# A change to a kernel

A Trainium2 kernel in raw Bass. Each change is traced through the code before it is run; then its result is given, and at the end why.

## The inputs

From the reference program:

~~~python
D_MODEL = 1024
BATCH = 1
SEQ = 512
DEPTH = 2
N_MEM = 256
EPS = 1e-6
POOL_WINDOWS = (2, 4, 8, 16)
POOL_MAX_W = max(POOL_WINDOWS)
POOL_GROUPS = len(POOL_WINDOWS)
POOL_WIDTH = D_MODEL // 2
POOL_GROUP_DIM = POOL_WIDTH // POOL_GROUPS
SGU_WIDTH = D_MODEL // 2
SGU_GROUPS = 4
SGU_GROUP_DIM = SGU_WIDTH // SGU_GROUPS
SGU_CHUNK = 128
EVEN_IN = POOL_WIDTH + 2 * SGU_WIDTH
DIL_HEADS = 8
DIL_HEAD_DIM = 64
DIL_WIDTH = DIL_HEADS * DIL_HEAD_DIM
DIL_PAIRS = ((128, 1), (512, 4), (2048, 16))
DIL_BLOCK = 128
ROPE_THETA = 500000.0
ROPE_DIM = DIL_HEAD_DIM // 4
RET_HEADS = 4
RET_HEAD_DIM = 128
RET_WIDTH = RET_HEADS * RET_HEAD_DIM
RET_CHUNK = 128
RET_THETA = 10000.0
ODD_SIZES = (DIL_WIDTH, DIL_WIDTH, DIL_WIDTH, RET_WIDTH, RET_WIDTH, RET_WIDTH, RET_WIDTH)
ODD_IN = sum(ODD_SIZES)
XATTN_HEADS = 4
XATTN_HEAD_DIM = D_MODEL // XATTN_HEADS
D_FF = -(-8 * D_MODEL // (3 * 256)) * 256
N_EVEN = (DEPTH + 1) // 2
N_ODD = DEPTH // 2
_drawn_inputs = setup_inputs
def setup_inputs(seed: int = 0) -> dict:
    key = jax.random.key(seed)
    ks = iter(jax.random.split(key, 32))
    f32 = jnp.float32
    def normal(shape, fan_in):
        return jax.random.normal(next(ks), shape, f32) * (fan_in ** -0.5)
    def gain(shape):
        return 1.0 + 0.02 * jax.random.normal(next(ks), shape, f32)
    return {
        "x": jax.random.normal(next(ks), (BATCH, SEQ, D_MODEL), f32),
        "mem": jax.random.normal(next(ks), (BATCH, N_MEM, D_MODEL), f32),
        "even_mix_norm": gain((N_EVEN, D_MODEL)),
        "even_w_in": normal((N_EVEN, D_MODEL, EVEN_IN), D_MODEL),
        "pool_w": normal((N_EVEN, POOL_GROUPS, POOL_GROUP_DIM, POOL_GROUP_DIM), POOL_GROUP_DIM),
        "pool_scale": gain((N_EVEN, POOL_WIDTH)),
        "sgu_norm": gain((N_EVEN, SGU_WIDTH)),
        "sgu_w": normal((N_EVEN, SGU_GROUPS, SGU_CHUNK, SGU_CHUNK), SGU_CHUNK),
        "sgu_b": gain((N_EVEN, SGU_GROUPS, SGU_CHUNK)),
        "even_w_out": normal((N_EVEN, POOL_WIDTH + SGU_WIDTH, D_MODEL), POOL_WIDTH + SGU_WIDTH),
        "odd_mix_norm": gain((N_ODD, D_MODEL)),
        "odd_w_in": normal((N_ODD, D_MODEL, ODD_IN), D_MODEL),
        "odd_w_out": normal((N_ODD, DIL_WIDTH + RET_WIDTH, D_MODEL), DIL_WIDTH + RET_WIDTH),
        "xattn_norm": gain((DEPTH, D_MODEL)),
        "mem_norm": gain((DEPTH, D_MODEL)),
        "xattn_wq": normal((DEPTH, D_MODEL, D_MODEL), D_MODEL),
        "xattn_wkv": normal((DEPTH, D_MODEL, 2 * D_MODEL), D_MODEL),
        "xattn_wo": normal((DEPTH, D_MODEL, D_MODEL), D_MODEL),
        "ffn_norm": gain((DEPTH, D_MODEL)),
        "ffn_w_gate_up": normal((DEPTH, D_MODEL, 2 * D_FF), D_MODEL),
        "ffn_w_down": normal((DEPTH, D_FF, D_MODEL), D_FF),
        "final_norm": gain((D_MODEL,)),
    }
def setup_inputs(seed=0):
    import zlib
    import numpy as np
    out = dict(_drawn_inputs(seed))
    spreads = {}
    factors = {'even_mix_norm': 3.057,
     'pool_scale': 4.463,
     'sgu_norm': 8.0,
     'sgu_b': 6.559,
     'odd_mix_norm': 4.555,
     'xattn_norm': 8.0,
     'mem_norm': 8.0,
     'ffn_norm': 3.24,
     'final_norm': 2.754}
    for name, (base, spread) in spreads.items():
        noise = np.random.default_rng([zlib.crc32(name.encode()), seed]).standard_normal(out[name].shape)
        drawn = base * np.exp(spread * noise) if base else spread * noise
        out[name] = __import__('jax').numpy.asarray(drawn.astype(out[name].dtype))
    for name, factor in factors.items():
        out[name] = (out[name] * factor).astype(out[name].dtype)
    return out
~~~

## The kernel

This version passes the check below. Parts that the changes do not touch are left out, as marked.

~~~python
from contextlib import ExitStack
import numpy as np
import concourse.bass as bass
from concourse import mybir
F32 = mybir.dt.float32
F32R = mybir.dt.float32r
ACT = mybir.ActivationFunctionType
ALU = mybir.AluOpType
AX = mybir.AxisListType
P = 128
D = 1024
S = 512
M = 256
KT = D // P
TT = S // P
MT = M // P
DFF = 2816
FT = DFF // P
EPS = 1e-6
LAYERS = 2
# ... lines 21 to 25 left out
DIL_H, RET_H, X_H = 8, 4, 4
DH = 64
# ... lines 28 to 34 stand in the diff
U_KV = 2 * KT
U_X = 2 * KT
F_DN, F_END = 2 * FT, 2 * FT + 3 * KT
# ... lines 38 to 45 left out
A_Q, A_XO, A_O, A_X = 0, 8, 16, 24
A_DN, A_F = 2 * PLAIN, 2 * PLAIN + KT
KV_ACC = (0, A_KV + A_MIX0 + A_X + A_F + B_MIX1)
MIX_ACC = (A_KV, KV_ACC[1] - B_MIX1)
X_ACC = (A_KV + A_MIX0, KV_ACC[1] + A_KV)
F_ACC = tuple(a + A_X for a in X_ACC)
STEP_B = {1: 0, 7: 1, 6: 2, 2: 3, 4: 4, 5: 5, 3: 6}
def pair_steps():
    steps = [(0, 1), (0, 7)]
    for q in range(PAIRS):
        if q + 1 < PAIRS:
            steps += [(q, 6), (q, 2), (q, 4), (q, 5), (q + 1, 1), (q + 1, 7), (q, 3)]
        else:
            steps += [(q, 6), (q, 2), (q, 5), (q, 4), (q, 3)]
# ... lines 60 to 68 stand in the diff
    def add(name, s):
        at[name] = len(who)
        who.extend(s)
    add("mem row", "v")
    add(("row", 0), "v")
    for layer in range(LAYERS):
# ... lines 75 to 91 left out
        add(("mean", 3 * layer + 1), "v")
        add(("row", 3 * layer + 1), "v")
        for name, h in X_ORDER:
# ... lines 95 to 104 stand in the diff
BLOCK = {0: (0, 512), 1: (512, 384), 3: (896, 128), 2: (1024, 256)}
ROWS = {0: (0, 128), 1: (128, 256), 2: (384, 384), 3: (768, 512)}
def program(nc, d):
    who, aux_at = aux_plan()
    with ExitStack() as ctx:
        def sem(name):
            return ctx.enter_context(nc.semaphore(name))
        def fixed(name, shape, dt=F32):
            return ctx.enter_context(nc.sbuf_tensor(name, shape, dt))
        base = (nc.sbuf_base + 31) // 32 * 32
        fixed("arena", [P, 136 * 256])
        def at(name, kib, shape, dt=F32):
            return nc.alloc_sbuf_tensor_at(name, shape, dt, offset=int(base + kib * 1024))
        act_f = at("act_f", 0, [P, FT, S])
# ... lines 119 to 121 left out
        uf_hi = at("uf_hi", 32, [P, KT, S], F32R)
        uf_lo = at("uf_lo", 48, [P, KT, S], F32R)
# ... lines 124 to 169 left out
        dpt = at("dpt", 120, [P, 2, 1280])
# ... lines 171 to 177 stand in the diff
        w_lo = fixed("w_lo", [P, RING, UW], F32R)
        memT = fixed("memT", [P, KT, M])
        tmp = fixed("tmp", [P, 4, S])
        copy_1, copy_u, copy_7 = tmp[:, 2, 0:S // 2], tmp[:, 2, S // 2:S], tmp[:, 3, 0:S // 2]
        junk = tmp[:, 0:2, :].rearrange("p a b -> p (a b)")
        fin_g = memT[:, 0:KT // 2, :].rearrange("p a b -> p (a b)")
        warm = fixed("warm", [P, 1])
        warm_w = at("warm_w", 126, [P, P])
        sqsum = fixed("sqsum", [P, S])
        rstd_row = fixed("rstd_row", [P, S])
        rstd_mrow = fixed("rstd_mrow", [P, M])
        ident = fixed("ident", [P, P])
        vecs = fixed("vecs", [P, C_ALL])
# ... lines 191 to 199 left out
        rstd_tok = fixed("rstd_tok", [P, TT])
# ... lines 201 to 212 left out
        auxs = [ctx.enter_context(nc.psum_tensor(f"aux{i}", [P, 512], F32)) for i in range(4)]
# ... lines 214 to 218 left out
        acc_drained = sem("acc_drained")
        aux_done = sem("aux_done")
        aux_free_v = sem("aux_free_v")
# ... lines 222 to 237 left out
        sq_ready = sem("sq_ready")
        sq_added = sem("sq_added")
        uhi_ready = sem("uhi_ready")
        u_ready = sem("u_ready")
        var_ready = sem("var_ready")
        rstd_ready = sem("rstd_ready")
# ... lines 244 to 259 left out
        prod_ready = sem("prod_ready")
# ... lines 261 to 269 left out
        product_done = sem("product_done")
        copied = sem("copied")
        quarter_ready = sem("quarter_ready")
# ... lines 273 to 290 left out
        out_ready_v = sem("out_ready_v")
        out_ready_a = sem("out_ready_a")
        out_in = sem("out_in")
        def lin(c, i, k):
            return c if i is None else i * k + c
        def aux_free(eng, t):
            if t >= 4:
                w = who[t - 4]
                eng.wait_ge(aux_free_v if w == "v" else aux_free_a, who[:t - 3].count(w))
        def slot_free(eng, n, i=None):
            ends, count = used[n]
# ... lines 302 to 305 left out
        ROUND = {0: 1, 1: 3, 2: 4, 3: 5, 4: 6, 5: 7, 6: 8}
# ... lines 307 to 325 left out
        def freed_v(t):
            return who[:t + 1].count("v")
        def freed_a(t):
            return who[:t + 1].count("a")
        def product_at(layer, q, m):
            return len(STEP_AT) * layer + STEP_AT[q, m]
# ... lines 332 to 338 stand in the diff
            return F_UNIT[layer] + 2 * PLAIN + 2 * q
# ... lines 340 to 352 left out
        def half(e):
            return slice(e * (S // 2), (e + 1) * (S // 2))
        used, mid = [], [0]
        def rows_used(t, tiles, per=1):
# ... lines 357 to 374 left out
        for layer in range(LAYERS):
# ... lines 376 to 401 left out
        def _(sp):
            def mem_part(q):
                sp.dma_start(memT[:, 2 * q:2 * q + 2, :], d["mem_t"][:, 2 * q:2 * q + 2, :]).then_inc(mem_in[q + 1], 16)
            def half_unit(j, e):
                c = slice(e * (UW // 2), (e + 1) * (UW // 2))
                sp.dma_start(raw[:, j, c], d["weights"][j, :, c]).then_inc(raw_in[j] if e else first_in[j], 16)
            for j in range(2):
                sp.dma_start(memT[:, j:j + 1, :], d["mem_t"][:, j:j + 1, :]).then_inc(mem_in[j], 16)
# ... lines 410 to 417 left out
            sp.dma_start(raw[:, 3, :], d["weights"][3]).then_inc(raw_in[3], 16)
            with sp.Fori(1, UNITS // RING) as i:
                for j in range(RING):
# ... lines 421 to 430 stand in the diff
                if n >= UNITS:
                    return
                s = n % RING
                act.wait_ge(raw_in[s], lin(16 * (n // RING + 1), i, 16))
                if n >= RING:
                    slot_free(act, n - RING, i)
                act.activation(w_hi[:, s, :], raw[:, s, :], ACT.Copy).then_inc(hi_ready, 1)
            def residual(norm, j, gcol, t):
                act.wait_ge(acc_drained, t + 1)
                dst = sqsum[:, :] if j == 0 else tmp[:, j % 2, :]
                if j >= 3:
                    act.wait_ge(sq_added, (KT - 1) * (norm - 1) + j - 2)
                act.activation(dst, hT[:, j, :], ACT.Square).then_inc(sq_ready, 1)
                if gcol is not None:
                    dst = uf_hi if norm in (2, 5) else u_hi
                    act.activation(dst[:, j, :], hT[:, j, :], ACT.Copy, scale=vecs[:, gcol + j:gcol + j + 1])\
                        .then_inc(uhi_ready, 1)
            def mem_hi_part(layer, j):
                act.wait_ge(mem_piece(j), 16)
                act.activation(mem_hi[:, j, :], memT[:, j, :], ACT.Copy,
                               scale=vecs[:, C_MN + 8 * layer + j:C_MN + 8 * layer + j + 1]).then_inc(mhi_ready, 1)
# ... lines 452 to 591 left out
            def ffn(layer):
# ... lines 593 to 596 left out
                def scaled_input():
                    act.wait_ge(acc_done, a0)
                    for k in range(KT):
                        c = C_FN + 8 * layer + k
                        ins = act.activation(un[:, k, :], hT[:, k, :], ACT.Copy, scale=vecs[:, c:c + 1])
                        if k % 4 == 3:
                            ins.then_inc(scaled_ready, 1)
# ... lines 604 to 609 left out
                def pair_hi(q):
                    n = pair_unit(layer, q)
                    act.wait_ge(raw_in[n % RING], 16 * (n // RING + 1))
                    act.wait_ge(s3_ready, PAIRS * layer + q + 1)
                    slot_free(act, n - RING)
                    slot_free(act, n + 1 - RING)
                    act.activation(pair_cols(w_hi, layer, q), pair_cols(raw, layer, q), ACT.Copy).then_inc(hi_ready, 2)
                def sum_hi(q):
                    act.wait_ge(s_ready, PAIRS * layer + q + 1)
                    act.activation(s_hi[q % 2][:, :, :], s_f[q % 2][:, :, :], ACT.Copy).then_inc(shi_ready, 1)
                def copy_product(q, m):
                    act.wait_ge(product_done, product_at(layer, q, m))
                    if q or layer:
                        act.wait_ge(quarter_ready, quarter_at(layer, q - 1, {1: 11, 6: 21, 7: 22}[m]))
                    dst, src = {1: (copy_1, region_a(q)), 6: (copy_u, region_a(q)), 7: (copy_7, region_e(q))}[m]
                    act.activation(dst, src, ACT.Copy).then_inc(copied, 1)
                def gate_first(q):
# ... lines 627 to 633 stand in the diff
                    act.activation(tmp[:, 0, half(1)], region_a(q), ACT.Silu).then_inc(gate_ready, 1)
                def act_hi_part(c):
                    if c < PLAIN // 2:
                        act.wait_ge(prod_ready, pr0 + 2 * c + 2)
                    else:
                        act.wait_ge(up_ready, third_at(layer, 2 * c - PLAIN, 3))
                    act.activation(act_hi[:, 2 * c:2 * c + 2, :], act_f[:, 2 * c:2 * c + 2, :], ACT.Copy)\
                        .then_inc(ahi_ready, 1)
                for f in range(PLAIN):
                    n = u0 + 2 * f
# ... lines 644 to 669 stand in the diff
                        gate_second(q - 1)
                    copy_product(q, 6)
                    if not last:
# ... lines 673 to 680 left out
                    if q + 2 < PAIRS:
                        pair_hi(q + 2)
                    elif not last:
# ... lines 684 to 693 stand in the diff
                for c in (3, 4, 5, 9, 10):
                    act_hi_part(c)
                norm = 3 * layer + 3
                for j in range(KT):
                    for e in range(3):
                        split(u0 + F_DN + 3 * j + e + LEAD)
# ... lines 700 to 706 stand in the diff
                if e == 0:
# ... lines 708 to 719 stand in the diff
                act.dma_start(cs_d[:, :, :], d["cs_d"]).then_inc(c1_in, 16)
# ... lines 721 to 724 left out
                def partners(r, t, far):
                    act.wait_ge(acc_drained, t + 1)
# ... lines 727 to 732 left out
                def dil_hi_part(r):
                    act.wait_ge(rot_ready, r + 1)
                    act.activation(dil_parts(r)[0][:, r % 4, :], turned_d[:, r % 3, :], ACT.Copy).then_inc(dhi_ready, 1)
# ... lines 736 to 742 left out
                def turned(h):
# ... lines 744 to 897 left out
        def _(dve):
# ... lines 899 to 903 left out
            def split(n, i=None):
                if n >= UNITS:
                    return
                s = n % RING
                dve.wait_ge(hi_ready, lin(n + 1, i, RING))
                dve.tensor_tensor(w_lo[:, s, :], raw[:, s, :], w_hi[:, s, :].bitcast(F32), ALU.subtract)\
                    .then_inc(lo_ready, 1)
            def acc(t):
                return accs[t % 4]
# ... lines 913 to 937 left out
            def scaled(t, dst, sems=None, f=None):
# ... lines 939 to 944 left out
                ins.then_inc(acc_drained, 1)
            def scaled_tok(t, dst, i):
                dve.wait_ge(acc_done, t + 1)
                dve.tensor_scalar(dst, acc(t)[:, :], rstd_tok[:, i:i + 1], None, ALU.mult).then_inc(acc_drained, 1)
# ... lines 949 to 954 left out
            def out_tile(j):
                k = aux_at["out"] + j
                if j == 0:
# ... lines 958 to 984 stand in the diff
                        split(u0 + per * j + e + LEAD)
# ... lines 986 to 989 left out
                    dve.wait_ge(acc_done, a0 + j + 1)
# ... lines 991 to 997 stand in the diff
                        mem_lo_part(layer, 2 * j + 1)
                if gcol is not None:
                    u_lo_part(norm, KT - 1, gcol)
            def kv_drain(layer, o):
# ... lines 1002 to 1009 left out
                ins.then_inc(acc_drained, 1)
# ... lines 1011 to 1151 left out
                def normalise(h):
                    dve.wait_ge(aux_free_a, freed_a(aux_at["xs", layer, h] + 1))
                    n = step(dve.reciprocal(pinv[:, h % 2, :], psums[:, h % 2, :]))
                    dve.wait_ge(dve_step, n)
                    for q in range(TT):
                        ins = dve.tensor_scalar(xp[:, h % 2, q, :], xp[:, h % 2, q, :], pinv[:, h % 2, q:q + 1],
                                                None, ALU.mult)
                    ins.then_inc(p_ready, 1)
# ... lines 1160 to 1191 left out
            def ffn(layer):
# ... lines 1193 to 1195 left out
                def normalised(e):
                    dve.wait_ge(scaled_ready, 2 * layer + e + 1)
                    tiles = un[:, 4 * e:4 * e + 4, :]
                    dve.tensor_tensor(tiles, tiles, rstd_row[:, :].rearrange("p (a s) -> p a s", a=1).broadcast_to([P, 4, S]),
                                      ALU.mult).then_inc(norm_ready, 1)
# ... lines 1201 to 1217 left out
                def b_lo_part(m):
                    dve.wait_ge(bhi_ready, 7 * layer + STEP_B[m] + 1)
                    dve.tensor_tensor(b_lo[:, STEP_B[m], :, :], b_raw(m), b_hi[:, STEP_B[m], :, :].bitcast(F32),
                                      ALU.subtract).then_inc(blo_ready, 1)
# ... lines 1222 to 1233 left out
                def last_sum(q, i):
                    n, sums = pair_unit(layer, q), s_f[q % 2]
                    if q >= 2:
                        dve.wait_ge(product_done, product_at(layer, q - 2, 3))
                    dve.wait_ge(dve_step, i)
                    dve.tensor_tensor(sums[:, 2, :], sums[:, 1, :], raw[:, n % RING, 512:1024], ALU.add).then_inc(s_ready, 1)
# ... lines 1240 to 1247 left out
                def quarter(q, c):
                    f = PLAIN + 2 * (q // 2) + c // 20
                    dst = (act_f[:, f, :] if q % 2 else tmp[:, c // 20, :])[:, half(1 if c == 22 else 0)]
                    m, of = {11: (2, 1), 21: (4, 6), 22: (5, 7)}[c]
                    dve.wait_ge(product_done, product_at(layer, q, m))
                    dve.wait_ge(copied, copy_at(layer, q, of))
                    if q % 2 == 0 and (q or layer):
                        dve.wait_ge(up_ready, third_at(layer, q - 1, 1 + c // 20))
                    part, copy = {11: (region_c(q), copy_1), 21: (region_e(q), copy_u), 22: (region_a(q), copy_7)}[c]
                    dve.tensor_tensor(dst, part, copy, ALU.add).then_inc(quarter_ready, 1)
                def up_first(q):
                    f = PLAIN + q - 1
                    dve.wait_ge(gate_ready, third_at(layer, q, 1))
                    dve.wait_ge(quarter_ready, quarter_at(layer, q, 11))
                    dve.tensor_tensor(act_f[:, f, half(0)], act_f[:, f, half(0)], tmp[:, 0, half(0)], ALU.mult)\
                        .then_inc(up_ready, 1)
# ... lines 1264 to 1270 stand in the diff
                    f = PLAIN + q - 1
                    dve.wait_ge(gate_ready, third_at(layer, q, 3))
                    dve.wait_ge(product_done, product_at(layer, q, 3))
                    dve.tensor_tensor(act_f[:, f, half(1)], region_a(q), tmp[:, 0, half(1)], ALU.mult).then_inc(up_ready, 1)
                def act_lo_part(c):
                    dve.wait_ge(ahi_ready, FT // 2 * layer + ACT_ORDER.index(c) + 1)
                    dve.tensor_tensor(act_lo[:, 2 * c:2 * c + 2, :], act_f[:, 2 * c:2 * c + 2, :],
                                      act_hi[:, 2 * c:2 * c + 2, :].bitcast(F32), ALU.subtract).then_inc(act_ready, 1)
                for f in range(PLAIN):
                    n, t = u0 + 2 * f, a0 + 2 * f
                    if n + LEAD < u0 + 2 * PLAIN:
                        split(n + LEAD)
                    if f == 0:
# ... lines 1284 to 1326 stand in the diff
                    if q and q % 2 == 0:
                        up_second(q - 1)
                    if last:
                        split(u0 + F_DN)
                        split(u0 + F_DN + 1)
# ... lines 1332 to 1342 stand in the diff
                        up_first(q)
                        up_tile(q)
# ... lines 1345 to 1355 stand in the diff
                a0, u0 = MIX_ACC[1], MIX_UNIT[1]
                def rotate(r):
                    dst = rot_tile(r)
# ... lines 1359 to 1385 left out
                def normalise(h):
                    dve.wait_ge(exp_ready, 4 * h + 4)
                    n = step(dve.reciprocal(pinv[:, h % 2, :], psums[:, h % 2, :]))
                    dve.wait_ge(dve_step, n)
                    for i in range(TT):
                        o, w = ROWS[i]
                        ins = dve.tensor_scalar(dp[:, h % 2, o:o + w], dp[:, h % 2, o:o + w],
                                                pinv[:, h % 2, i:i + 1], None, ALU.mult)
                    ins.then_inc(p_ready, 1)
# ... lines 1395 to 1456 left out
                for p in range(DIL_H // 2):
# ... lines 1458 to 1466 left out
                    y_lo_part(p, acc(t)[:, :], PHM1 + p + 1, acc_drained)
                    if p + 1 < DIL_H // 2:
                        maxima(p + 1, 1)
                    side(second)
# ... lines 1471 to 1483 stand in the diff
                    dve.wait_ge(acc_done, t + 1)
                    for i in range(TT):
                        n = step(dve.bn_stats(stats[:, i, :], acc(t)[:, i * P:(i + 1) * P]))
# ... lines 1487 to 1491 left out
                def head_shift(h):
                    dve.wait_ge(rrstd_ready, h + 1)
                    dve.scalar_tensor_tensor(out=rshift[:, h, :], in0=mv[:, h, :, 0], scalar=-1.0, in1=rrstd[:, h, :],
                                             op0=ALU.mult, op1=ALU.mult).then_inc(rshift_ready, 1)
                def gated(h):
                    t = aux_at["rt", h]
                    dve.wait_ge(aux_done, t + 1)
                    dve.wait_ge(silu_ready, PLAIN + h + 1)
# ... lines 1500 to 1528 left out
        def _(pe):
# ... lines 1530 to 1580 left out
            def mean(norm):
                t = aux_at["mean", norm]
                aux_free(pe, t)
                pe.wait_ge(sq_added, (KT - 1) * norm)
                for i in range(TT):
                    ins = pe.transpose(auxs[t % 4][:, i * P:(i + 1) * P], sqsum[:, i * P:(i + 1) * P], ident[:, :])
                ins.then_inc(aux_done, 1)
            def row(norm):
                t = aux_at["row", norm]
                aux_free(pe, t)
                pe.wait_ge(rstd_ready, ROUND[norm] + 1)
                for i in range(TT):
                    ins = pe.transpose(auxs[t % 4][:, i * P:(i + 1) * P], rstd_tok[:, i:i + 1].broadcast_to([P, P]),
                                       ident[:, :])
                ins.then_inc(aux_done, 1)
            def stats_after(norm, first=0, second=1):
                def f(q):
                    if q == first:
                        mean(norm)
                    if q == second:
                        row(norm)
                return f
            def u_in(norm):
                return lambda k: pe.wait_ge(u_ready, 8 * norm + k + 1)
# ... lines 1605 to 1673 left out
            def cross_attention(layer):
# ... lines 1675 to 1728 left out
                for j in range(KT):
                    rows_unit(u0 + KT + j, a0 + A_O + j, y_hi, y_lo,
                              before=(lambda k: pe.wait_ge(acc_drained, a0 + A_XO + k + 1)) if j == 0 else None)
            def turn_out(j):
# ... lines 1733 to 1740 stand in the diff
                for i in range(2):
                    tok = slice((2 * e + i) * P, (2 * e + i + 1) * P)
# ... lines 1743 to 1755 stand in the diff
                    t = F_ACC[1] + A_DN + KT - 1 + e
                    acc_free(t)
                    for q, kn in enumerate((8, 8, 6)):
# ... lines 1759 to 1762 left out
                        for k in range(8 * q, 8 * q + kn):
# ... lines 1764 to 1785 stand in the diff
                def product(q, m):
# ... lines 1787 to 1797 left out
                    if m in (1, 7):
# ... lines 1799 to 1805 stand in the diff
                        pe.wait_ge(slo_ready, PAIRS * layer + q + 1)
# ... lines 1807 to 1811 left out
                    if m == 3:
                        pe.wait_ge(quarter_ready, quarter_at(layer, q, 22))
                    for k in range(4):
                        w = slice(k * P, (k + 1) * P)
                        x_h, x_l = b_hi[:, STEP_B[m], k, :], b_lo[:, STEP_B[m], k, :]
                        pe.matmul(out, hi[:, w], x_h, start=(k == 0 and m in (1, 2, 7)), stop=False, skip_group_check=True)
# ... lines 1818 to 1832 stand in the diff
                        return
                    for e, kn in enumerate((8, 8, 6)):
                        rows_unit(u0 + F_DN + 3 * j + e, a0 + A_DN + j, act_hi, act_lo, k0=8 * e, kn=kn,
# ... lines 1836 to 1842 stand in the diff
                cols_units(u0 + U_DV, a0 + B_V, u_hi, u_lo, TT, before=u_in(3), after=stats_after(3))
                for j in range(8):
                    rows_unit(u0 + U_DQK + j, a0 + B_QK + j, u_hi, u_lo)
                def scores(p, rows):
                    pe.wait_ge(dlo_ready, 5 + p)
                    for i in rows:
                        tok, keys = slice(i * P, (i + 1) * P), slice(0, (i + 1) * P)
# ... lines 1850 to 1997 left out
    count = (past & (dist <= 128)).astype(int) + (past & (dist % 4 == 0)) + (past & (dist % 16 == 0))
    band = np.where(count > 0, np.log(np.maximum(count, 1)), NEG).astype(np.float32)
    tok = np.arange(P)
# ... lines 2001 to 2029 left out
        parts = (rows(w["xattn_wkv"][layer][:, 0:D]), cols(w["xattn_wkv"][layer][:, D:]))
        for part in parts if layer else parts[::-1]:
            put(part)
    for layer in range(LAYERS):
# ... lines 2034 to 2060 left out
def kernel(**inputs):
# ... lines 2062 to 2064 left out
    def columns(v):
        return v.reshape(-1, P).T
    arrays = dict(constants())
    arrays["x"] = np.ascontiguousarray(w["x"])
    arrays["x_t"] = np.ascontiguousarray(w["x"][0].reshape(S, KT, P).transpose(2, 1, 0))
    arrays["mem_t"] = np.ascontiguousarray(w["mem"][0].reshape(M, KT, P).transpose(2, 1, 0))
# ... lines 2071 to 2077 stand in the diff
    arrays["sgu_b"] = np.ascontiguousarray(np.broadcast_to(w["sgu_b"][0].reshape(1, -1), (P, 4 * P)))
    arrays["sgu_g"] = np.ascontiguousarray(np.broadcast_to(w["sgu_norm"][0][None], (P, S)))
    arrays["final_g"] = np.ascontiguousarray(np.broadcast_to(w["final_norm"][None], (P, D)))
# ... lines 2081 to 2087 stand in the diff
~~~

## The check

Each version is built for the chip and then run in the instruction-level simulator with its race detector on. The run must end, and the outputs must be finite and agree with the reference within bounds. A version can fail by a data race, a semaphore race, a deadlock, NaN or inf, wrong values, a read of memory that it has not written, or a refusal by the build. The simulator fills memory that was never written with NaN and refuses most reads of bytes that still belong to an earlier tile.

## Change 1, to the kernel above

~~~diff
--- before.py
+++ after.py
@@ -28,7 +28,7 @@
 NEG = -1e30
 WARM = 10
 HALVED = 3
-PLAIN = 6
+PLAIN = 4
 PAIRS = FT - PLAIN
 U_V, U_A, U_OUT0, U_MIX0 = 0, 4, 12, 20
 U_DV, U_DQK, U_RV, U_RQK, U_RG, U_OUT1, U_MIX1 = 0, 4, 12, 16, 24, 28, 36
@@ -60,9 +60,10 @@
     return steps
 STEP_AT = {step: n + 1 for n, step in enumerate(pair_steps())}
 ACT_ORDER = (0, 1, 2, 6, 7, 8, 3, 4, 5, 9, 10)
-C_EVEN, C_ODD, C_XN, C_FN, C_MN, C_PS, C_ALL = 0, 8, 16, 32, 48, 64, 68
+C_EVEN, C_ODD, C_XN, C_FN, C_MN, C_PS, C_FG, C_ALL = 0, 8, 16, 32, 48, 64, 68, 76
 RET_ORDER = (("rs", 1), ("rs", 2), ("rs", 3), ("rv", 0), ("rv", 1), ("rv", 2), ("rv", 3), ("rt", 0), ("rt", 1),
              ("rt", 2), ("rt", 3))
+TURNED = 5
 X_ORDER = (("xs", 0), ("xs", 1), ("xt", 0), ("xs", 2), ("xt", 1), ("xs", 3), ("xt", 2), ("xt", 3))
 def aux_plan():
     who, at = [], {}
@@ -95,10 +96,10 @@
             add((name, layer, h), "aa" if name == "xs" else "vv")
         add(("mean", 3 * layer + 2), "v")
         add(("row", 3 * layer + 2), "v")
-    add("out", "v" * 7)
+    add("out", "v" * TURNED)
     for e in range(2):
-        add(("last", e), "v")
         add(("mean", 6, e), "v")
+        add(("row", 6, e), "-")
     return who, at
 def pair_places(p):
     return [(3 * p + n, 4 * p + c) for n, c in enumerate((0, 2, 3))], 4 * p + 1
@@ -171,7 +172,9 @@
         k_tok = at("k_tok", 120, [P, RET_H, 3 * P])
         u_hi = at("u_hi", 88, [P, KT, S], F32R)
         u_lo = at("u_lo", 104, [P, KT, S], F32R)
-        y_tok = at("y_tok", 88, [P, TT, D])
+        out_f0 = at("out_f0", 88, [P, KT, S // 2])
+        out_f1 = at("out_f1", 96, [P, KT - TURNED, S // 2])
+        out_tok = at("out_tok", 100, [P, 2, TURNED * P])
         hT = fixed("hT", [P, KT, S])
         raw = fixed("raw", [P, RING, UW])
         w_hi = fixed("w_hi", [P, RING, UW], F32R)
@@ -332,7 +335,10 @@
         def copy_at(layer, q, m):
             return 3 * (PAIRS * layer + q) + {1: 1, 7: 2, 6: 3}[m]
         def quarter_at(layer, q, c):
-            return 3 * (PAIRS * layer + q) + {11: 1, 21: 2, 22: 3}[c]
+            order = (11, 21, 22) if q % PAIRS < PAIRS - 1 else (11, 22, 21)
+            return 3 * (PAIRS * layer + q) + order.index(c) + 1
+        def quarters_at(layer, q):
+            return 3 * (PAIRS * layer + q + 1)
         def third_at(layer, q, n):
             return 3 * (PAIRS // 2 * layer + q // 2) + n
         def pair_unit(layer, q):
@@ -421,10 +427,13 @@
                     sp.wait_ge(lo_ready, i * RING + (j - RING + 1))
                     sp.dma_start(raw[:, j, :], d["weights"][bass.ds(i * RING + j, 1)].rearrange("a p n -> p (a n)"))\
                         .then_inc(raw_in[j], 16)
-            for t in range(TT):
-                sp.wait_ge(out_ready_a if t % 2 else out_ready_v, t // 2 + 1)
-                sp.dma_start(d["out"][0, t * P:(t + 1) * P, :], y_tok[:, t, :]).then_inc(out_in, 16)
-            sp.wait_ge(out_in, 16 * TT)
+            parts = [(out_f0[:, 0:4, :], 1, 0), (out_f0[:, 4:8, :], 2, 4), (out_f1[:, 0:2, :], 3, 8), (out_f1[:, 2:3, :], 4, 10)]
+            for tiles, count, first in parts:
+                sp.wait_ge(out_ready_v, count)
+                n = tiles.shape[1] * (S // 2)
+                sp.dma_start(d["out"][:, first * (S // 2):first * (S // 2) + n].rearrange("p (j t) -> p j t", t=S // 2), tiles)\
+                    .then_inc(out_in, 16)
+            sp.wait_ge(out_in, 16 * 5)
         @block.scalar
         def _(act):
             def split(n, i=None):
@@ -627,7 +636,7 @@
                     act.wait_ge(quarter_ready, quarter_at(layer, q, 11))
                     act.activation(tmp[:, 0, half(0)], tmp[:, 0, half(0)], ACT.Silu).then_inc(gate_ready, 1)
                 def gate_tile(q):
-                    act.wait_ge(quarter_ready, quarter_at(layer, q, 22))
+                    act.wait_ge(quarter_ready, quarters_at(layer, q))
                     act.activation(tmp[:, 1, :], tmp[:, 1, :], ACT.Silu, scale=-1.0).then_inc(gate_ready, 1)
                 def gate_second(q):
                     act.wait_ge(product_done, product_at(layer, q, 3))
@@ -644,26 +653,25 @@
                     for e in range(2):
                         if n + e + LEAD < u0 + 2 * PLAIN:
                             split(n + e + LEAD)
+                        if f == 0 and e == 0:
+                            scaled_input()
                         if (e == 1) == (f == 0):
                             act.wait_ge(acc_drained, a0 + 2 * f + 1)
                             act.activation(tmp[:, f % 2, :], tmp[:, f % 2, :], ACT.Silu).then_inc(silu_ready, 1)
-                    if f == 0:
-                        scaled_input()
-                    if f == 2:
+                    if f == 1:
                         b_hi_part(1)
                         b_hi_part(7)
                         b_hi_part(6)
                         b_hi_part(2)
-                    if f == 3:
+                    if f == 2:
                         b_hi_part(4)
                         b_hi_part(5)
                         b_hi_part(3)
-                    if f == PLAIN - 2:
                         pair_hi(0)
                         sum_hi(0)
                 copy_product(0, 1)
+                copy_product(0, 7)
                 pair_hi(1)
-                copy_product(0, 7)
                 for q in range(PAIRS):
                     last = q == PAIRS - 1
                     if q % 2:
@@ -684,10 +692,10 @@
                         split(u0 + F_DN)
                         split(u0 + F_DN + 1)
                     else:
-                        split(u0 + F_DN + 2)
                         act.wait_ge(product_done, product_at(layer, PAIRS - 2, 3))
                         for c in (6, 7, 8):
                             act_hi_part(c)
+                        split(u0 + F_DN + 2)
                     if not last:
                         copy_product(q + 1, 7)
                 act.wait_ge(product_done, product_at(layer, PAIRS - 1, 3))
@@ -700,7 +708,7 @@
                     if layer == LAYERS - 1 and j == KT - 1:
                         for e in range(2):
                             last_squares(e)
-                            last_scale(e)
+                        last_scale()
                     else:
                         residual(norm, j, C_ODD if layer == 0 else None, a0 + A_DN + j)
             def last_squares(e):
@@ -708,12 +716,15 @@
                     act.wait_ge(sq_added, (KT - 1) * 5 + KT - 3)
                 act.wait_ge(acc_drained, F_ACC[1] + A_DN + KT + e)
                 act.activation(tmp[:, 1, half(e)], hT[:, KT - 1, half(e)], ACT.Square).then_inc(sq_ready, 1)
-            def last_scale(e):
-                act.wait_ge(aux_free_v, freed_v(aux_at["last", e]))
-                act.wait_ge(rstd_ready, ROUND[6] + 1 + e)
-                t = 2 * e + 1
-                act.activation(y_tok[:, t, :], y_tok[:, t, :], ACT.Copy, scale=rstd_tok[:, t:t + 1])\
-                    .then_inc(out_ready_a, 1)
+            def last_scale():
+                act.wait_ge(aux_free_v, freed_v(aux_at["out"] + TURNED - 1))
+                act.wait_ge(rstd_ready, ROUND[6] + 2)
+                for t in range(2):
+                    act.activation(out_tok[:, t, :], out_tok[:, t, :], ACT.Copy, scale=rstd_tok[:, 2 + t:3 + t])\
+                        .then_inc(out_ready_a, 1)
+                act.wait_ge(out_ready_a, 2)
+                act.dma_start(d["out"][:, 11 * (S // 2):].rearrange("p (t f) -> p t f", t=2), out_tok[:, :, :])\
+                    .then_inc(out_in, 16)
             def odd_mixer():
                 a0, u0 = MIX_ACC[1], MIX_UNIT[1]
                 act.wait_ge(acc_done, a0)
@@ -958,27 +969,27 @@
                     dve.wait_ge(fin_in, 16)
                 w = slice(j * P, (j + 1) * P)
                 dve.wait_ge(aux_done, k + 1)
-                dve.tensor_tensor(y_tok[:, :, w], auxs[k % 4][:, :].rearrange("p (t f) -> p t f", t=TT),
-                                  fin_g[:, w].rearrange("p (a f) -> p a f", a=1).broadcast_to([P, TT, P]),
+                dve.tensor_tensor(out_tok[:, :, w], auxs[k % 4][:, 0:S // 2].rearrange("p (t f) -> p t f", t=2),
+                                  fin_g[:, w].rearrange("p (a f) -> p a f", a=1).broadcast_to([P, 2, P]),
                                   ALU.mult).then_inc(aux_free_v, 1)
             def last_half(e):
                 t = F_ACC[1] + A_DN + KT - 1 + e
                 dve.wait_ge(acc_done, t + 1)
                 dve.tensor_tensor(hT[:, KT - 1, half(e)], hT[:, KT - 1, half(e)], acc(t)[:, 0:S // 2], ALU.add)\
                     .then_inc(acc_drained, 1)
-                if e == 0:
-                    out_tile(KT - 2)
-                k, w = aux_at["last", e], slice((KT - 1) * P, KT * P)
-                dve.wait_ge(aux_done, k + 1)
-                dve.tensor_tensor(y_tok[:, 2 * e:2 * e + 2, w], auxs[k % 4][:, 0:S // 2].rearrange("p (t f) -> p t f", t=2),
-                                  fin_g[:, w].rearrange("p (a f) -> p a f", a=1).broadcast_to([P, 2, P]),
-                                  ALU.mult).then_inc(aux_free_v, 1)
                 k = aux_at["mean", 6, e]
                 dve.wait_ge(aux_done, k + 1)
                 dve.tensor_scalar(var_e[:, 2 * e:2 * e + 2], auxs[k % 4][:, 0:2], EPS, None, ALU.add).then_inc(aux_free_v, 1)
-                dve.wait_ge(rstd_ready, ROUND[6] + 1 + e)
-                dve.tensor_scalar(y_tok[:, 2 * e, :], y_tok[:, 2 * e, :], rstd_tok[:, 2 * e:2 * e + 1], None, ALU.mult)\
-                    .then_inc(out_ready_v, 1)
+                k = aux_at["row", 6, e]
+                dve.wait_ge(aux_done, k + 1)
+                dve.wait_ge(acc_drained, F_ACC[1] + A_DN + KT + e)
+                tiles = range(TURNED, KT) if e else range(KT)
+                for j in tiles:
+                    dst = out_f1[:, j - TURNED, :] if e else out_f0[:, j, :]
+                    ins = dve.scalar_tensor_tensor(out=dst, in0=hT[:, j, half(e)], scalar=vecs[:, C_FG + j:C_FG + j + 1],
+                                                   in1=auxs[k % 4][:, 0:S // 2], op0=ALU.mult, op1=ALU.mult)
+                    if j in ((TURNED + 1, KT - 1) if e else (3, KT - 1)):
+                        ins.then_inc(out_ready_v, 1)
             def residual_phase(layer, norm, a0, u0, per, gcol, with_mem=False):
                 for j in range(KT):
                     for e in range(per):
@@ -991,7 +1002,7 @@
                     dve.tensor_tensor(hT[:, j, :], hT[:, j, :], acc(a0 + j)[:, :], ALU.add).then_inc(acc_drained, 1)
                     if gcol is not None and j:
                         u_lo_part(norm, j - 1, gcol)
-                    if norm == 6 and j:
+                    if norm == 6 and 0 < j <= TURNED:
                         out_tile(j - 1)
                     if with_mem and j < KT // 2:
                         mem_lo_part(layer, 2 * j)
@@ -1264,7 +1275,7 @@
                 def up_tile(q):
                     f = PLAIN + q
                     dve.wait_ge(gate_ready, third_at(layer, q, 2))
-                    dve.wait_ge(quarter_ready, quarter_at(layer, q, 22))
+                    dve.wait_ge(quarter_ready, quarters_at(layer, q))
                     dve.scalar_tensor_tensor(out=act_f[:, f, :], in0=act_f[:, f, :], scalar=-1.0, in1=tmp[:, 1, :],
                                              op0=ALU.mult, op1=ALU.mult).then_inc(up_ready, 1)
                 def up_second(q):
@@ -1284,43 +1295,38 @@
                         mean_to_var(norm)
                         split(n + 1 + LEAD)
                         make_row(norm)
+                        normalised(0)
+                        normalised(1)
+                    if f == 1:
+                        b_sum(7)
+                        b_sum(5)
+                    if f == 2:
+                        b_lo_part(1)
+                        b_lo_part(7)
+                    if f == 3:
+                        b_lo_part(4)
+                        b_lo_part(5)
+                        b_lo_part(3)
                     dve.wait_ge(acc_done, t + 1)
                     dve.tensor_tensor(tmp[:, f % 2, :], acc(t)[:, :], rstd_row[:, :], ALU.mult).then_inc(acc_drained, 1)
                     if f and n + 1 + LEAD < u0 + 2 * PLAIN:
                         split(n + 1 + LEAD)
                     if f == 1:
-                        normalised(0)
+                        b_sum(6)
+                        b_sum(4)
                     if f == 2:
-                        b_sum(7)
-                        b_sum(5)
+                        b_lo_part(6)
+                        b_lo_part(2)
+                        i = first_sums(0)
+                        last_sum(0, i)
                     if f == 3:
-                        b_lo_part(1)
-                        b_lo_part(7)
-                    if f == 4:
-                        b_lo_part(4)
-                        b_lo_part(5)
-                        b_lo_part(3)
-                    if f == PLAIN - 1:
                         pair_lo(0)
                         sum_lo(0)
                     dve.wait_ge(acc_done, t + 2)
-                    dve.tensor_tensor(tmp[:, 2 + f % 2, :], acc(t + 1)[:, :], rstd_row[:, :], ALU.mult)\
-                        .then_inc(acc_drained, 1)
+                    dve.tensor_tensor(act_f[:, f, :], acc(t + 1)[:, :], rstd_row[:, :], ALU.mult)                        .then_inc(acc_drained, 1)
                     dve.wait_ge(silu_ready, SILU[layer] + f + 1)
                     dve.wait_ge(acc_drained, t + 2)
-                    dve.tensor_tensor(act_f[:, f, :], tmp[:, 2 + f % 2, :], tmp[:, f % 2, :], ALU.mult)\
-                        .then_inc(prod_ready, 1)
-                    if f == 1:
-                        normalised(1)
-                    if f == 2:
-                        b_sum(6)
-                        b_sum(4)
-                    if f == 3:
-                        b_lo_part(6)
-                        b_lo_part(2)
-                    if f == PLAIN - 2:
-                        i = first_sums(0)
-                        last_sum(0, i)
+                    dve.tensor_tensor(act_f[:, f, :], act_f[:, f, :], tmp[:, f % 2, :], ALU.mult)                        .then_inc(prod_ready, 1)
                 i = first_sums(1)
                 for q in range(PAIRS):
                     last = q == PAIRS - 1
@@ -1332,11 +1338,17 @@
                     else:
                         last_sum(q + 1, i)
                         pair_lo(q + 1)
-                    quarter(q, 11)
-                    quarter(q, 21)
-                    if not last:
+                    if last:
+                        act_lo_part(6)
+                        quarter(q, 11)
+                        quarter(q, 22)
+                        act_lo_part(7)
+                        quarter(q, 21)
+                    else:
+                        quarter(q, 11)
+                        quarter(q, 21)
                         sum_lo(q + 1)
-                    quarter(q, 22)
+                        quarter(q, 22)
                     if q + 2 < PAIRS:
                         i = first_sums(q + 2)
                     if q % 2:
@@ -1345,11 +1357,12 @@
                     if q in (10, 12, 14):
                         act_lo_part((q - 10) // 2)
                     if last:
-                        split(u0 + F_DN + 2)
-                        for c in (6, 7, 8):
-                            act_lo_part(c)
+                        act_lo_part(8)
                 up_second(PAIRS - 1)
-                for c in (3, 4, 5, 9, 10):
+                for c in (3, 4, 5):
+                    act_lo_part(c)
+                split(u0 + F_DN + 2)
+                for c in (9, 10):
                     act_lo_part(c)
                 residual_phase(layer, 3 * layer + 3, a0 + A_DN, u0 + F_DN, 3, C_ODD if layer == 0 else None)
             def odd_mixer():
@@ -1471,13 +1484,13 @@
                     if p + 1 < DIL_H // 2:
                         normalise(2 * p + 2)
                     side_rotate(second)
-                    if p + 1 < DIL_H // 2:
-                        normalise(2 * p + 3)
-                    else:
+                    if p + 1 == DIL_H // 2:
                         decayed(0)
                         for h in range(RET_H):
                             carried(h)
                     side(third)
+                    if p + 1 < DIL_H // 2:
+                        normalise(2 * p + 3)
                     side_rotate(third)
                 def head_stats(h):
                     t = a0 + B_R + h
@@ -1733,8 +1746,9 @@
                 k = aux_at["out"] + j
                 aux_free(pe, k)
                 pe.wait_ge(acc_drained, F_ACC[1] + A_DN + j + 1)
-                for t in range(TT):
-                    ins = pe.transpose(auxs[k % 4][:, t * P:(t + 1) * P], hT[:, j, t * P:(t + 1) * P], ident[:, :])
+                for t in range(2):
+                    tok = slice((2 + t) * P, (3 + t) * P)
+                    ins = pe.transpose(auxs[k % 4][:, t * P:(t + 1) * P], hT[:, j, tok], ident[:, :])
                 ins.then_inc(aux_done, 1)
             def last_sum(e, first, squares):
                 k = aux_at["mean", 6, e]
@@ -1743,13 +1757,13 @@
                     ins = pe.matmul(auxs[k % 4][:, i:i + 1], squares[:, tok], mean_w[:, :], start=first and i == 0,
                                     stop=not first and i == 1)
                 return ins
-            def last_turn(e):
-                k = aux_at["last", e]
+            def last_row(e):
+                k = aux_at["row", 6, e]
                 aux_free(pe, k)
-                pe.wait_ge(acc_drained, F_ACC[1] + A_DN + KT + e)
+                pe.wait_ge(rstd_ready, ROUND[6] + 1 + e)
                 for i in range(2):
-                    tok = slice((2 * e + i) * P, (2 * e + i + 1) * P)
-                    ins = pe.transpose(auxs[k % 4][:, i * P:(i + 1) * P], hT[:, KT - 1, tok], ident[:, :])
+                    ins = pe.transpose(auxs[k % 4][:, i * P:(i + 1) * P],
+                                       rstd_tok[:, 2 * e + i:2 * e + i + 1].broadcast_to([P, P]), ident[:, :])
                 ins.then_inc(aux_done, 1)
             def last_tile():
                 for e in range(2):
@@ -1764,22 +1778,21 @@
                             w = slice((k - 8 * q) * P, (k - 8 * q + 1) * P)
                             ins = three(accs[t % 4][:, 0:S // 2], w_hi[:, s, w], w_lo[:, s, w],
                                         act_hi[:, k, half(e)], act_lo[:, k, half(e)], k == 0, k == FT - 1)
-                        if e == 0 and q == 0:
-                            turn_out(KT - 2)
+                            if e == 1 and k == 3:
+                                aux_free(pe, aux_at["mean", 6, 0])
+                                pe.wait_ge(sq_added, (KT - 1) * 5 + KT - 2)
+                                last_sum(0, True, sqsum)
+                                pe.wait_ge(sq_ready, 8 * 5 + KT)
+                                last_sum(0, False, tmp[:, 1, :]).then_inc(aux_done, 1)
                         if e == 1 and q == 0:
-                            last_turn(0)
-                            aux_free(pe, aux_at["mean", 6, 0])
-                            pe.wait_ge(sq_added, (KT - 1) * 5 + KT - 2)
-                            last_sum(0, True, sqsum)
-                            pe.wait_ge(sq_ready, 8 * 5 + KT)
-                            last_sum(0, False, tmp[:, 1, :]).then_inc(aux_done, 1)
+                            last_row(0)
                         if e == 1 and q == 1:
                             aux_free(pe, aux_at["mean", 6, 1])
                             last_sum(1, True, sqsum)
                     ins.then_inc(acc_done, 1)
-                last_turn(1)
                 pe.wait_ge(sq_ready, 8 * 5 + KT + 1)
                 last_sum(1, False, tmp[:, 1, :]).then_inc(aux_done, 1)
+                last_row(1)
             def ffn(layer):
                 norm = 3 * layer + 2
                 u0, a0 = F_UNIT[layer], F_ACC[layer]
@@ -1799,7 +1812,7 @@
                         if q < 2:
                             pe.wait_ge(acc_drained, a0 + 2 * PLAIN - 3 + 2 * q + m // 7)
                         else:
-                            pe.wait_ge(quarter_ready, quarter_at(layer, q - 2, 22))
+                            pe.wait_ge(quarter_ready, quarters_at(layer, q - 2))
                     if m == 1 and q >= 2:
                         pe.wait_ge(up_ready if q % 2 else gate_ready, third_at(layer, q - 2, 3))
                     if m == 6:
@@ -1818,15 +1831,21 @@
                         pe.matmul(out, hi[:, w], x_l, start=False, stop=False, skip_group_check=True)
                         ins = pe.matmul(out, lo[:, w], x_h, start=False, stop=(k == 3), skip_group_check=True)
                     ins.then_inc(product_done, 1)
+                def first_unit(k):
+                    pe.wait_ge(u_ready, 8 * norm + k + 1)
+                    if k == 5:
+                        mean(norm)
+                def second_unit(k):
+                    if k == 4:
+                        row(norm)
                 for n in range(2 * PLAIN):
-                    rows_unit(u0 + n, a0 + n, uf_hi, uf_lo, before=u_in(norm) if n == 0 else None)
-                    stats_after(norm)(n)
+                    rows_unit(u0 + n, a0 + n, uf_hi, uf_lo, before={0: first_unit, 1: second_unit}.get(n))
                 for q, m in pair_steps():
                     product(q, m)
                 for j in range(KT):
                     if j in (0, 2):
                         q = PAIRS - 2 + j // 2
-                        pe.wait_ge(quarter_ready, quarter_at(layer, q, 22))
+                        pe.wait_ge(quarter_ready, quarters_at(layer, q))
                         pe.wait_ge(up_ready if j else gate_ready, third_at(layer, q, 3))
                     if layer == LAYERS - 1 and j == KT - 1:
                         last_tile()
@@ -1836,7 +1855,7 @@
                                   last=(e == 2),
                                   before=(lambda k: pe.wait_ge(act_ready, FT // 2 * layer + ACT_ORDER.index(k // 2) + 1))
                                   if j == 0 else None)
-                    if layer == LAYERS - 1 and j:
+                    if layer == LAYERS - 1 and 0 < j <= TURNED:
                         turn_out(j - 1)
             def odd_mixer():
                 a0, u0 = MIX_ACC[1], MIX_UNIT[1]
@@ -2071,7 +2090,7 @@
     arrays["mem"] = np.ascontiguousarray(w["mem"])
     arrays["weights"] = weight_units(w)
     arrays["vecs"] = np.ascontiguousarray(np.concatenate(
-        [columns(w[k]) for k in ("even_mix_norm", "odd_mix_norm", "xattn_norm", "ffn_norm", "mem_norm", "pool_scale")],
+        [columns(w[k]) for k in ("even_mix_norm", "odd_mix_norm", "xattn_norm", "ffn_norm", "mem_norm", "pool_scale", "final_norm")],
         axis=1))
     arrays["ws_t"] = np.ascontiguousarray(w["sgu_w"][0].transpose(2, 0, 1))
     arrays["pool_w"] = np.ascontiguousarray(w["pool_w"][0].transpose(1, 0, 2))
@@ -2081,7 +2100,14 @@
     nc = bacc.Bacc("TRN2", target_bir_lowering=False, num_devices=1, dynamic_dma_scratch_size=1024)
     named = {f"in_{k}": a for k, a in arrays.items()}
     d = {k: nc.dram_tensor(f"in_{k}", a.shape, F32, kind="ExternalInput").ap() for k, a in arrays.items()}
-    d["out"] = nc.dram_tensor("out_h", (1, S, D), F32, kind="ExternalOutput").ap()
+    d["out"] = nc.dram_tensor("out_h", (P, TT * D), F32, kind="ExternalOutput").ap()
     program(nc, d)
     r = run_bass_kernel_spmd(nc, [named], core_ids=[0])
-    return r.results[0]["out_h"]
+    parts, half, turned = r.results[0]["out_h"], S // 2, TURNED * P
+    out = np.empty((1, S, D), np.float32)
+    out[0, 0:half] = parts[:, 0:KT * half].reshape(P, KT, half).transpose(2, 1, 0).reshape(half, D)
+    out[0, half:, turned:] = parts[:, KT * half:(2 * KT - TURNED) * half].reshape(P, KT - TURNED, half)\
+        .transpose(2, 1, 0).reshape(half, D - turned)
+    out[0, half:, 0:turned] = parts[:, (2 * KT - TURNED) * half:].reshape(P, 2, turned).transpose(1, 0, 2)\
+        .reshape(half, turned)
+    return out
~~~

### Trace

1. Inventory.
 - Constants: `PLAIN` 6 to 4, so `PAIRS` 16 to 18. `vecs` grows 68 to 76 columns.
 - `aux_plan`: 7 "out" tiles become `TURNED`=5, "last" goes, "row" with owner "-" comes.
 - Memory: `y_tok` (88..104 KiB) becomes `out_f0`, `out_f1`, `out_tok`.
 - `quarter_at` order for the last pair, new `quarters_at`.
 - Output DMAs: four on SP, one on ACT.
 - FFN: ACT and DVE work moved between plain iterations; up product goes straight into `act_f`; `act_lo_part(6..8)` earlier; `split(F_DN+2)` later; `pair_hi(1)` after `copy_product(0, 7)`.
 - Tail: `last_scale`, `last_row`, `last_tile`, `out_tile`, `last_half`.
 - Mixer: `normalise(2*p+3)` moved after `side(third)`.
 - Host: final_norm columns and reassembly.

2. Accumulator numbering. `A_DN = 2*PLAIN` goes 12 to 8 and `A_F` 20 to 16. Both shift by 4, so every `accs[t % 4]` keeps its bank. Product (0,1) waits `acc_drained` a0+8-3 = a0+5, (0,7) a0+6, (1,1) a0+7, (1,7) a0+8: the last four plain tiles.

3. `act_hi_part` with PLAIN=4: c=0,1 use `prod_ready`; c=2 waits `third_at(layer, 0, 3)`; c=8 uses pair 12; c=10 uses pair 16, the last couple. DVE's `act_lo_part(2)` at q=14 is long after pair 1. Unit totals 2*FT are independent of PLAIN.

4. Quarter counts. For q=17 DVE issues 11, 22, 21 and `order` is (11, 22, 21). Product (17,3) waits `quarter_at(...,22)` = base+2, so region_a has been read. Quarter 22 needs product 5 and copy 7, and the last pair issues 5 before 4. In layer 1, q=0, `copy_product` asks for `quarter_at(1, -1, m)`: -1 % 18 = 17 selects the last order and 3*(18-1) the right base. Readers of both quarters use `quarters_at`, base+3. Counts agree.

5. Can the last pair deadlock? -side order aside, ahead of the quarters DVE does `act_lo_part(6)`, waiting for ACT's `act_hi_part(6)`. ACT gets there after `copy_product(17, 6)` and `product_done` (16,3). (16,3) needs quarter (16,22), issued in DVE's q=16 trip; (17,6) needs `sum_lo(17)` and the copy of (17,1), both earlier too. No wait leads back to DVE's q=17 work. DVE's later `split(u0 + F_DN + 2)` follows act_lo 3..5, whose ACT halves need product (17,3), needing only quarter 22.

6. `act_lo_part(6)` now runs while pair 17 multiplies. Does `act_lo` tile 12 overlap live operands? Its address is left out. 44 KiB each for `act_f`, `act_hi` and a separate `act_lo` plus the old 16 KiB `y_tok` would exceed 136 KiB, so in-place `act_lo` is the likely layout and would be harmless.

7. Plain loop. ACT f=0: `split`, then `scaled_input` (waits `acc_done` a0). DVE: mean_to_var, split, make_row, normalised(0), (1). PE takes the mean at k=5 of unit 0, the row at k=4 of unit 1; these write an aux bank, so the open acc group's bits stay. mean then row keeps aux order, and neither depends on unit 0's drain. `act_f[:, f, :]` is written from `acc(t + 1)`; the in-place multiply waits `acc_drained` t+2, exactly a0+2f+2, and `silu_ready`. `tmp[:, 2:4]` loses its reader, so `copy_1` meets fewer hazards.

8. Sums moved ahead of B parts. DVE now does `first_sums(0)`, `last_sum(0, i)` in f=2 and `b_lo_part(4/5/3)` in f=3; before, every b_lo preceded them. ACT's `sum_hi(0)` waits only `s_ready`, so it may write `s_hi[0]` while DVE reads `b_raw(3)`. Does that memory overlap? If `un` lies at 64..80 KiB it might share bytes with the sum buffers; if at 16..32 it does not. Those addresses are left out, so this stays an open risk, not a finding.

9. `copy_product(0, 7)` before `pair_hi(1)`: product (0,7) is the second step and needs nothing of pair 1. `copy_at` order 1, 7, 6 is kept.

10. Aux tail. Let X be the first "out": out X..X+4, mean0 X+5, row0 X+6, mean1 X+7, row1 X+8. `aux_free` looks at X+1, X+2, X+3, X+4, all "v"; "-" is never asked for. PE increments `aux_done` as out0..4 (j=1..5), mean0 (e=1, k=3), row0 (after q=0), mean1, row1: plan order. DVE frees in the same order.

11. `last_half(0)`: add, mean to var, row0, then eight tiles. PE's mean0 needs ACT's squares, which need that add; ACT no longer stops for a scale between halves. DVE waits `acc_drained` F+A_DN+8+e after its own add; a semaphore is one of the cures that the Trainium skill's VectorE page names for a same-engine read-after-write. The multiply takes one PSUM tensor, one SBUF tensor and a [P,1] scalar: legal.

12. `out_ready_v`: j=3, 7 then j=6, 7 give 1..4; SP waits 1..4 on tiles 0:4, 4:8, 0:2, 2:3. ACT waits `out_ready_a` 2 before its DMA. `out_in` totals 5*16 = 80.

13. Memory: `out_f0` 88..96, `out_f1` 96..99, `out_tok` 100..105 KiB, disjoint. The new 104..105 KiB is written only after down-projection tile 1, when products and `u_lo` readers have finished. `out_tok` is complete at `freed_v(X+4)`, which `last_scale` waits for.

14. Vectors: 8+8+16+16+16+4+8 = 76, `C_FG`=68. That is 32 more bytes per partition; the total cannot be formed. Output: 2048+768+1280 = 4096 = TT*D; host slices at 2048 and 2816 match, and 3*128 = 384 = D-640. Token index t*128+p matches `out_tok`.

15. Mixer: `normalise(2p+3)` after `side(third)`. A cycle would need PE to require that head's `p_ready` before the third side tile. PE's order is left out; the printed lines show no such need.

16. Weighing. Counts, banks, waits and output layout close. The riskiest new access is out_tok/out_f0 over arena bytes, closed by the `aux_done` and `acc_drained` waits. The hidden address in step 8 and hidden PE order in step 15 remain. A pass is the forecast; failing that, a data race around `s_hi[0]`.

Verdict before the run: it passes the check (chance of passing: 71 in 100).

### Result

The version passed the check.

## Why change 1 passed

A near version failed with a data race:

~~~text
RaceCondition: Single-core race (core 0)
WRITE(tmp) without proper synchronization with prior op READ(tmp) which is DVE instruction #281, but this WRITE is only synchronized with DVE instructions through #278.
Prior Instruction I-3081 : DVE TensorTensor wait:S[acc_drained]>=72 out=[dt.float32@act_f_49_set+1536:[[11264, 128], [1, 512]]] in=[dt.float32@tmp_set+1536:[[2048, 128], [1, 512]], dt.float32@tmp_set+512:[[2048, 128], [1, 512]]] op=AluOpType.mult  update:S[prod_ready]++1
[cut]
~~~

From that version to this one:

~~~diff
--- before.py
+++ after.py
@@ -1324,8 +1324,8 @@
                         sum_lo(0)
                     dve.wait_ge(acc_done, t + 2)
-                    dve.tensor_tensor(tmp[:, 2 + f % 2, :], acc(t + 1)[:, :], rstd_row[:, :], ALU.mult)                        .then_inc(acc_drained, 1)
+                    dve.tensor_tensor(act_f[:, f, :], acc(t + 1)[:, :], rstd_row[:, :], ALU.mult)                        .then_inc(acc_drained, 1)
                     dve.wait_ge(silu_ready, SILU[layer] + f + 1)
                     dve.wait_ge(acc_drained, t + 2)
-                    dve.tensor_tensor(act_f[:, f, :], tmp[:, 2 + f % 2, :], tmp[:, f % 2, :], ALU.mult)                        .then_inc(prod_ready, 1)
+                    dve.tensor_tensor(act_f[:, f, :], act_f[:, f, :], tmp[:, f % 2, :], ALU.mult)                        .then_inc(prod_ready, 1)
                 i = first_sums(1)
                 for q in range(PAIRS):
~~~

The easiest place to break was `tmp` slot 3. The change moves `copy_product(0, 7)` ahead of `pair_hi(1)`, and that copy writes `copy_7`, which is `tmp[:, 3, 0:S // 2]`. The printed `acc_drained` wait of product (0,7) is a0 + 2·4 - 3 + 1 = a0+6, the second drain of f=2; some of its other waits are in left-out lines.

In the near version the up drain of f=3 still went to `tmp[:, 2 + f % 2, :]`, slot 3, and the following multiply read it. The message shows that multiply: it reads `tmp_set+1536` (slot 3) and `tmp_set+512` (slot 1) after `acc_drained>=72`, which fits t+2 = a0+8. The write was ordered only through DVE #278, while the read is #281. The writer is cut; it is likely ACT's copy (0,7).

Here the drain writes `act_f[:, f, :]` and the multiply reads `act_f` and `tmp[:, f % 2, :]`, so no plain trip touches slot 3.

In the kernel before the change the slot 3 read existed too. There `pair_hi(1)` stood before `copy_product(0, 7)`, and its `s3_ready` wait likely meets an increment in `first_sums(1)`, issued after the last multiply; that increment is in left-out lines.

The rule comes from the message: an overwrite must be ordered after the earlier read.

On a chip. No chip run of this version is shown, and a pass in the simulator leaves that open.

The trace in hindsight. The forecast was right, but the decisive hazard was only brushed. Step 7 says `tmp[:, 2:4]` "loses its reader", which is the deciding fact, yet applies it to `copy_1`; the exposed buffer is `copy_7` in slot 3. Step 9 checks the moved copy against product (0,7) alone and does not ask what the `s3_ready` wait of `pair_hi(1)` had ordered.

The recounts hold: products at a0+5 to a0+8, 76 vector columns, `out_in` 80, 4096 output columns.

Step 6 rested on a guessed `act_lo` layout, step 8 on hidden sum-buffer addresses, step 15 on hidden PE order. The pass settles these doubts for the simulator.

To carry over. When a copy into a scratch slot is moved ahead of another step on its engine, check which wait of that step had ordered the slot's last reader, and whether that reader still exists.
